# A change to a kernel

A Trainium2 kernel in Tile for eight cores. Each change is traced through the code before it is run; then its result is given, and at the end why.

## The inputs

From the reference program:

~~~python
D_MODEL = 1024
BATCH = 1
SEQ = 1024
DEPTH = 1
GLA_HEADS = 4
GLA_DK = 64
GLA_DV = 128
GLA_RANK = 16
GLA_TAU = 16.0
GLA_CHUNK = 16
DIFF_HEADS = 4
DIFF_DH = 64
DIFF_DV = 2 * DIFF_DH
Q_BLOCK = 128
ALIBI_MAX_BIAS = 8.0
D_FF = 2816
EPS = 1e-6
N_BRANCH = 2
N_MOD = 9
GLA_KW = GLA_HEADS * GLA_DK
GLA_VW = GLA_HEADS * GLA_DV
DIFF_QW = DIFF_HEADS * 2 * DIFF_DH
DIFF_VW = DIFF_HEADS * DIFF_DV
IN_SIZES = (GLA_KW, GLA_KW, GLA_VW, GLA_VW, GLA_RANK, DIFF_QW, DIFF_QW, DIFF_VW, N_BRANCH * D_MODEL)
IN_COLS = GLA_KW * 2 + GLA_VW * 2 + GLA_RANK + DIFF_QW * 2 + DIFF_VW + N_BRANCH * D_MODEL
kernel_name = "hybrid_gla_diffattn_macaron_adaln"
_drawn_inputs = setup_float32
def setup_float32(seed: int = 0) -> dict:
    key = jax.random.key(0)
    ks = jax.random.split(key, 24)
    L, D = DEPTH, D_MODEL
    nrm = jax.random.normal
    def gain(k, n):
        return 1.0 + 0.02 * nrm(k, (L, n), jnp.float32)
    return {
        "x": nrm(ks[0], (BATCH, SEQ, D), jnp.float32),
        "c": nrm(ks[1], (BATCH, D), jnp.float32),
        "w_ada": nrm(ks[2], (L, D, N_MOD * D), jnp.float32) * (0.5 * D ** -0.5),
        "b_ada": 0.02 * nrm(ks[3], (L, N_MOD * D), jnp.float32),
        "ffn1_norm": gain(ks[4], D),
        "ffn1_w_in": nrm(ks[5], (L, D, 2 * D_FF), jnp.float32) * D ** -0.5,
        "ffn1_w_out": nrm(ks[6], (L, D_FF, D), jnp.float32) * D_FF ** -0.5,
        "mix_norm": gain(ks[7], D),
        "w_in": nrm(ks[8], (L, D, IN_COLS), jnp.float32) * D ** -0.5,
        "gla_alpha_w2": nrm(ks[9], (L, GLA_RANK, GLA_KW), jnp.float32) * GLA_RANK ** -0.5,
        "gla_alpha_b": 0.1 * nrm(ks[10], (L, GLA_KW), jnp.float32),
        "gla_head_norm": gain(ks[11], GLA_DV),
        "diff_lq1": 0.1 * nrm(ks[12], (L, DIFF_DH), jnp.float32),
        "diff_lk1": 0.1 * nrm(ks[13], (L, DIFF_DH), jnp.float32),
        "diff_lq2": 0.1 * nrm(ks[14], (L, DIFF_DH), jnp.float32),
        "diff_lk2": 0.1 * nrm(ks[15], (L, DIFF_DH), jnp.float32),
        "diff_head_norm": gain(ks[16], DIFF_DV),
        "w_branch_a": nrm(ks[17], (L, GLA_VW, D), jnp.float32) * GLA_VW ** -0.5,
        "w_branch_b": nrm(ks[18], (L, DIFF_VW, D), jnp.float32) * DIFF_VW ** -0.5,
        "w_out": nrm(ks[19], (L, D, D), jnp.float32) * D ** -0.5,
        "ffn2_norm": gain(ks[20], D),
        "ffn2_w_in": nrm(ks[21], (L, D, 2 * D_FF), jnp.float32) * D ** -0.5,
        "ffn2_w_out": nrm(ks[22], (L, D_FF, D), jnp.float32) * D_FF ** -0.5,
        "final_norm": 1.0 + 0.02 * nrm(ks[23], (D,), jnp.float32),
    }
def setup_float32(seed=0):
    import zlib
    import numpy as np
    out = dict(_drawn_inputs(seed))
    spreads = {}
    factors = {'b_ada': 2.951,
     'ffn1_norm': 8.0,
     'mix_norm': 8.0,
     'gla_alpha_b': 8.0,
     'gla_head_norm': 23.342,
     'diff_lq1': 7.387,
     'diff_lk1': 3.125,
     'diff_lq2': 64.0,
     'diff_lk2': 6.233,
     'diff_head_norm': 64.0,
     'ffn2_norm': 30.442,
     'final_norm': 8.42}
    for name, (base, spread) in spreads.items():
        noise = np.random.default_rng([zlib.crc32(name.encode()), seed]).standard_normal(out[name].shape)
        drawn = base * np.exp(spread * noise) if base else spread * noise
        out[name] = __import__('jax').numpy.asarray(drawn.astype(out[name].dtype))
    for name, factor in factors.items():
        out[name] = (out[name] * factor).astype(out[name].dtype)
    return out
def setup_inputs():
    return {k: jnp.asarray(v).astype(jnp.bfloat16) for k, v in setup_float32(0).items()}
~~~

## The kernel

This version passes the check below. Parts that the changes do not touch are left out, as marked.

~~~python
import numpy as np
from concourse import mybir, bass
from concourse.libnrt import (
    TRN2_NUM_CORES_PER_NODE as NODE,
    PhysicalAddress,
    get_dma_mask_from_physical,
    logical_to_physical_core_id,
)
from concourse.kernels.custom_comms.operand import DstId, remote_transfer
BF = mybir.dt.bfloat16
HF = mybir.dt.float16
F32 = mybir.dt.float32
I16 = mybir.dt.int16
AF = mybir.ActivationFunctionType
OP = mybir.AluOpType
G = [list(range(8))]
SYNC = mybir.DependencyInfo(mybir.DependencyClass.Sync, mybir.DependencyReason.DATA)
EPS = 1e-6
LAM0 = 0.2
def input_shard_spec():
    return {
        "ffn1_w_out": (None, "hbm", None),
        "ffn2_w_out": (None, "hbm", None),
    }
def _table():
    t = np.zeros((8, 16), np.float32)
    for r in range(8):
        h, z = r // 2, r % 2
        t[r, 0:8] = [1.0 if m < r else 0.0 for m in range(8)]
        t[r, 8] = float(z == 0)
        t[r, 9] = float(z == 1)
        t[r, 10] = 128.0 * z
        t[r, 11] = 8.0 * 2.0 ** (-8.0 * (h + 1) / 4.0)
    return t
class Plan:
    def __init__(self, caps):
        self.caps, self.ops, self.users, self.tag = caps, [], {}, {}
    def op(self, fn, eng, deps=(), use=(), new=(), after=0):
        o = dict(fn=fn, eng=eng, deps=list(deps), use=list(use) + [n for _, n in new], new=[t for t, _ in new], after=after, id=len(self.ops))
        for t, n in new:
            self.tag[n] = t
        for n in o["use"]:
            self.users.setdefault(n, []).append(o["id"])
        o["names"] = [n for _, n in new]
        self.ops.append(o)
        return o
# ... lines 47 to 60 left out
        def tokens(tag, skip=()):
            out = []
            for n in live.get(tag, []):
                u = self.users[n]
                out.append(max(end[i] for i in u) if all(i in end for i in u) else float("inf"))
            return out
        def est(o, e):
            t = free.get(e, 0)
            for d in o["deps"]:
                t = max(t, end[d["id"]] + d["after"] + (70 if d["on"] == e else 200))
            for tag in set(o["new"]):
                need, busy = o["new"].count(tag), sorted(tokens(tag))
                spare = self.caps[tag] - need
                if len(busy) > spare:
                    t = max(t, busy[len(busy) - spare - 1] + 100)
            return t
# ... lines 77 to 102 left out
def kernel(tc, ins, outs):
    nc = tc.nc
    V, S, P, T = nc.vector, nc.scalar, nc.gpsimd, nc.tensor
# ... lines 106 to 111 left out
            def mask(a, b):
                pa = logical_to_physical_core_id(base + a, arm.node_id_4, trn_type="TRN2")
                pb = logical_to_physical_core_id(base + b, arm.node_id_4, trn_type="TRN2")
                return pb, get_dma_mask_from_physical(pa, pb)
# ... lines 116 to 133 left out
        def __init__(self, bufs):
            self.bufs = bufs
            self.ctx = tc.collective(replica_groups=G, shared_outs=[b for g in bufs for b in (g if isinstance(g, list) else [g])] + [dmy[:]], sems=len(bufs) + 1)
            self.cc = self.ctx.__enter__()
            self.passed = self.cc.remote_sem_update_broadcast(self.cc.sems[-1]).ins
        def cast(self, i, src, **how):
            cc = self.cc
            inc = cc.remote_dma_broadcast_einops(self.bufs[i], src, remote_sem=cc.sems[i], **how)
            cc.wait_inc(cc.sems[i], inc, acquire=[self.bufs[i]])
        def swap(self, i, src):
            cc = self.cc
            put(cc, cc.sems[i], lambda r: r ^ 1, lambda r: self.bufs[i], lambda r: src, [self.bufs[i]])
        def close(self):
            self.cc.wait_inc(self.cc.sems[-1], self.passed.remote_sem_inc(), acquire=[dmy[:]])
            self.ctx.__exit__(None, None, None)
        def to_root(self, i, slot, src):
            cc = self.cc
            put(cc, cc.sems[i], lambda r: 0 if r else None, slot, lambda r: src, self.bufs[i])
# ... lines 152 to 155 left out
    ):
        def big():
            return pp.tile([128, 2, 512], F32, name="big", tag="big", bufs=2)
        def sm(shape=(128, 512), dt=F32):
            return pp.tile(list(shape), dt, name="sm", tag="sm", bufs=4)
        def ring(shape):
            return sb.tile(list(shape), BF, name="w", tag="w", bufs=22)
        def s4(shape, dt=F32):
            return sb.tile(list(shape), dt, name="s4", tag="s4", bufs=4)
        def s2(shape, dt=BF):
            return sb.tile(list(shape), dt, name="s2", tag="s2", bufs=5)
        def st(n=8):
            return sb.tile([128, n], F32, name="st", tag="st", bufs=16)
        dmy = sb.tile([128, 8], F32, name="dmy")
        wada = ins["w_ada"]
        crow = sb.tile([8, 128], BF, name="crow")
        rows1 = sb.tile([24, 128], BF, name="rows1")
        rows2 = sb.tile([76, 128], BF, name="rows2")
        def vec(v, c0=0, n=None):
            v = v[0, :].rearrange("(a b) -> a b", b=128)
            return v if n is None else v[c0 : c0 + n, :]
        S.dma_start(out=crow[:], in_=vec(ins["c"]))
        S.dma_start(out=rows1[0:8, :], in_=vec(ins["ffn1_norm"]))
        S.dma_start(out=rows1[8:24, :], in_=vec(ins["b_ada"], 0, 16))
        x2 = sb.tile([128, 2, 1024], BF, name="x2", tag="X4a")
        nc.sync.dma_start(out=x2[:, 0, :], in_=ins["x"][0, bass.ds(pid * 128, 128), :])
        adaA = sb.tile([128, 8, 256], BF, name="adaA", tag="X4c")
# ... lines 183 to 186 left out
        def ld(out, in_):
            n = out.shape[1]
            h = max(1, n // 2)
            for k in range(0, n, h):
                i = nc.sync.dma_start(out=out[:, k : k + h], in_=in_[:, k : k + h])
                if len(flow) == 4:
                    tc.add_manual_dep(i.ins, adaA_dma.ins.name, SYNC, reason="dma window")
                win = 5 if len(flow) < 40 else 3
                if len(flow) >= win:
                    tc.add_manual_dep(i.ins, flow[-win].ins.name, SYNC, reason="dma window")
                flow.append(i)
        def ffn_in_piece(W, c):
            wd = 256 if c else 128
            c0 = max(0, c * 256 - 128)
            if c == 0:
                first = ring((128, 2, 8, 128))
                t = [first[:, 0], first[:, 1]]
            else:
                t = [ring((128, 8, 256))[:] for _ in range(2)]
            for gu in range(2):
                ld(out=t[gu], in_=W[0, :, bass.ds(z * 1408 + (gu * 2816 + c0), wd)].rearrange("(k p) f -> p k f", p=128))
            return t
        def load_rows(W, n):
            ts = []
            for c in range((n + 1) // 2):
                m = min(2, n - 2 * c)
                t = ring((128, m, 1024))
                ld(out=t[:], in_=W[0, c * 256 : c * 256 + m * 128, :].rearrange("(k p) f -> p k f", p=128))
                ts.append(t)
            return ts
        def load_cols(W, c0, n):
            ts = []
            for c in range(0, n, 256):
                t = ring((128, 8, 256))
                ld(out=t[:], in_=W[0, :, c0 + c : c0 + c + 256].rearrange("(k p) f -> p k f", p=128))
                ts.append(t)
            return ts
# ... lines 224 to 231 left out
        tab = sb.tile([128, 16], F32, name="tab")
# ... lines 233 to 235 left out
        w2b = sb.tile([16, 256], BF, name="w2b")
        nc.sync.dma_start(out=w2b[:], in_=ins["gla_alpha_w2"][0, :, :])
        lqk = sb.tile([128, 4, 64], BF, name="lqk")
# ... lines 239 to 248 left out
        ones = sb.tile([128, 128], BF, name="ones")
        mh = sb.tile([128, 8], F32, name="mh")
        epsc = sb.tile([128, 1], F32, name="epsc")
# ... lines 252 to 254 left out
        ident = sb.tile([128, 128], BF, name="ident")
        P.affine_select(out=ident[:], in_=ones[:], pattern=[[-1, 128]], compare_op=OP.is_equal, fill=0.0, base=0, channel_multiplier=1)
        identh = sb.tile([128, 128], HF, name="identh")
        V.tensor_copy(out=identh[:], in_=ident[:])
        cmask = sb.tile([128, 128], I16, name="cmask")
        ones16 = sb.tile([128, 128], I16, name="ones16")
        P.memset(ones16[:], 1)
        P.affine_select(out=cmask[:], in_=ones16[:], pattern=[[1, 128]], compare_op=OP.is_ge, fill=0.0, base=0, channel_multiplier=-1)
        def rstd(out, ssq, n, w):
            t = sb.tile([128, w], F32, name="rst%d" % w, tag="rst%d" % w, bufs=2)
            V.tensor_scalar(out=t[:], in0=ssq, scalar1=1.0 / n, scalar2=EPS, op0=OP.mult, op1=OP.add)
            P.tensor_tensor(out=out, in0=t[:], in1=mh[:, 0:w], op=OP.pow)
        def rstd_act(out, ssq, n):
            S.activation(out=out, in_=ssq, func=AF.Ln, scale=1.0 / n, bias=epsc[:])
            S.activation(out=out, in_=out, func=AF.Exp, scale=-0.5)
        pc = sm((128, 8), BF)
        T.transpose(pc[:, 0:8], crow[:], ident[0:8, 0:8])
        cact = sb.tile([128, 8], HF, name="cact")
        S.activation(out=cact[:], in_=pc[:, 0:8], func=AF.Silu)
        ssx = st(3)
        junk = s2((128, 1024))
        S.activation(out=junk[:], in_=x2[:, 0, :], func=AF.Square, accum_out=ssx[:, 0:1])
# ... lines 277 to 279 left out
        def warmup(n):
            for _ in range(n):
                T.matmul(warm[:, 0:128], ones[:], ones[:], start=True, stop=True)
        def busy(n):
            t = big()
            for _ in range(n):
                T.matmul(t[:, 0, 0:128], ones[:], ones[:], start=True, stop=True)
        warmup(24)
        cols1 = sb.tile([128, 24], F32, name="cols1")
        V.tensor_copy(out=cols1[:], in_=pc1[:, 0:24])
        modc = sb.tile([128, 72], F32, name="modc")
        gA = sb.tile([128, 8, 2], F32, name="gA")
        gB = sb.tile([128, 8, 7], F32, name="gB")
        def ada(wt, nt, dst):
            pm = sm((128, 8))
            for t in range(nt):
                for k in range(8):
                    T.matmul(pm[:, t : t + 1], wt[t // 2][:, k, (t % 2) * 128 : (t % 2) * 128 + 128], cact[:, k : k + 1], start=(k == 0), stop=(k == 7))
            mine = sb.tile([128, nt], F32, name="mine%d" % nt)
            V.tensor_copy(out=mine[:], in_=pm[:, 0:nt])
            link.cast(0, mine[:], repeat="R p f -> S p R f")
# ... lines 301 to 305 left out
        mine = sb.tile([128, 2], F32, name="mine2")
        V.tensor_copy(out=mine[:], in_=pm[:, 0:2])
        junk = s2((128, 1024))
        V.scalar_tensor_tensor(out=junk[:, 0:512], in0=x2[:, 1, 0:512], scalar=1.0, in1=x2[:, 1, 0:512], op0=OP.mult, op1=OP.mult, accum_out=ssx[:, 1:2])
        junk = s2((128, 1024))
        S.activation(out=junk[:, 0:512], in_=x2[:, 1, 512:1024], func=AF.Square, accum_out=ssx[:, 2:3])
        V.tensor_tensor(out=ssx[:, 1:2], in0=ssx[:, 1:2], in1=ssx[:, 2:3], op=OP.add)
        rx = st(2)
        t2_ = st(2)
        V.tensor_scalar(out=t2_[:, 0:2], in0=ssx[:, 0:2], scalar1=1.0 / 1024, scalar2=EPS, op0=OP.mult, op1=OP.add)
# ... lines 316 to 319 left out
        dgx = sb.tile([128, 2, 128], HF, name="dgx")
# ... lines 321 to 327 left out
        A1 = sb.tile([128, 8], F32, name="A1")
        V.tensor_tensor(out=modc[:, 0:16], in0=gA[:].rearrange("p a b -> p (a b)"), in1=cols1[:, 8:24], op=OP.add)
        V.scalar_tensor_tensor(out=A1[:], in0=modc[:, 8:16], scalar=1.0, in1=cols1[:, 0:8], op0=OP.add, op1=OP.mult)
        uT = sb.tile([128, 2, 8, 128], HF, name="uT", tag="uT")
# ... lines 332 to 337 left out
        recvb = [sb.tile([128, 4, 128], HF, name="recvb%d" % i) for i in range(2)]
        rcvA = [sb.tile([128, 8, 128], HF, name="rcvA%d" % i) for i in range(3)]
        kvg = sb.tile([128, 8, 130], F32, name="kvg", tag="X4c")
        rcvB = sb.tile([128, 8, 128], HF, name="rcvB")
        u3p = sb.tile([128, 1, 8, 128], BF, name="u3p")
        link = Link([gB[:], recvb[0][:], recvb[1][:], rcvA[0][:], rcvA[1][:], rcvA[2][:], kvg[:], rcvB[:], u3p[:, 0]])
        xT = sb.tile([128, 8, 128], BF, name="xT", tag="Y3")
        aT = sb.tile([128, 11, 256], HF, name="aT", tag="aT6")
        cols2 = sb.tile([128, 76], F32, name="cols2")
        w2 = sb.tile([16, 256], F32, name="w2")
        T8 = sb.tile([128, 1024], F32, name="T8", tag="X4b")
        P.iota(out=T8[:], pattern=[[1, 1024]], base=-768, channel_multiplier=-1, allow_small_or_imprecise_dtypes=True)
        P.tensor_scalar(out=T8[:], in0=T8[:], scalar1=tab[:, 10:11], scalar2=None, op0=OP.subtract)
        tm = s4((128, 1024))
        P.tensor_scalar(out=tm[:], in0=T8[:], scalar1=0.0, scalar2=-3e30, op0=OP.is_gt, op1=OP.mult)
        P.tensor_scalar(out=T8[:], in0=T8[:], scalar1=tab[:, 11:12], scalar2=None, op0=OP.mult)
        P.tensor_tensor(out=T8[:], in0=T8[:], in1=tm[:], op=OP.add)
        nm = sb.tile([128, 8], F32, name="nm")
        zz = sb.tile([128, 8], F32, name="zz")
        lp = sb.tile([128, 2, 64], F32, name="lp")
        ls = st(2)
        gz = sb.tile([128, 2], F32, name="gz")
        ggl = sb.tile([128, 1], F32, name="ggl")
# ... lines 361 to 381 left out
        def ffn_in_ft(uT, wi, dst, ft, toks, dt, scale):
# ... lines 383 to 389 left out
            sg = sb.tile([128, n * 128], dt, name="sg", tag="sg", bufs=3)
            S.activation(out=sg[:], in_=ps[:, 0, 0 : n * 128], func=AF.Silu)
            a, b = sg[:], ps[:, 1, 0 : n * 128]
            if n == 1:
                a, b = [t.rearrange("p (b t) -> p b t", b=2) for t in (a, b)]
            V.scalar_tensor_tensor(out=dst, in0=a, scalar=scale, in1=b, op0=OP.mult, op1=OP.mult)
        for ft in range(11):
            ffn_in_ft(uT, f1i, aT[:, ft, :], ft, slice(0, 2), HF, 0.125)
            misc(ft)
        V.tensor_tensor(out=modc[:, 16:72], in0=gB[:].rearrange("p a b -> p (a b)"), in1=cols2[:, 16:72], op=OP.add)
        gt1 = sb.tile([128, 8], F32, name="gt1")
        gt2 = sb.tile([128, 8], F32, name="gt2")
        gt3 = sb.tile([128, 8], F32, name="gt3")
        A2 = sb.tile([128, 8], F32, name="A2")
        A3 = sb.tile([128, 8], F32, name="A3")
        V.tensor_scalar(out=gt1[:], in0=modc[:, 16:24], scalar1=4.0, scalar2=None, op0=OP.mult)
        V.tensor_scalar(out=gt2[:], in0=modc[:, 40:48], scalar1=0.5, scalar2=None, op0=OP.mult)
        V.tensor_scalar(out=gt3[:], in0=modc[:, 64:72], scalar1=0.5, scalar2=None, op0=OP.mult)
        V.scalar_tensor_tensor(out=A2[:], in0=modc[:, 32:40], scalar=1.0, in1=cols2[:, 0:8], op0=OP.add, op1=OP.mult)
        V.scalar_tensor_tensor(out=A3[:], in0=modc[:, 56:64], scalar=1.0, in1=cols2[:, 8:16], op0=OP.add, op1=OP.mult)
        WI = ins["w_in"]
# ... lines 411 to 414 left out
        wga = sb.tile([128, 8, 16], BF, name="wga")
# ... lines 416 to 419 left out
        sendb = [sb.tile([128, 4, 128], HF, name="sendb%d" % i, tag="sb%d" % i) for i in range(2)]
        h1T = sb.tile([128, 8, 128], F32, name="h1T")
        def out_T(c, wt, rhs, nk):
            ps = sm((128, 4, 128))
            for i in range(4):
                for k in range(nk):
                    T.matmul(ps[:, i, :], wt[k // 2][:, k % 2, (4 * c + i) * 128 : (4 * c + i) * 128 + 128], rhs(k), start=(k == 0), stop=(k == nk - 1))
            return ps
        for c in range(2):
            o = out_T(c, f1o, lambda k: aT[:, k, 128:256], 11)
            for i in range(4):
                S.activation(out=sendb[c][:, i, :], in_=o[:, i, :], func=AF.Copy, scale=gt1[:, 4 * c + i : 4 * c + i + 1])
        S.preload_act_table_set("natural_log_exp_and_others")
        S.activation(out=ls[:, 0:2], in_=ls[:, 0:2], func=AF.Exp)
        nlam = sb.tile([128, 1], F32, name="nlam")
        V.tensor_scalar(out=nlam[:], in0=ls[:, 1:2], scalar1=ls[:, 0:1], scalar2=LAM0, op0=OP.subtract, op1=OP.subtract)
        isc = sb.tile([128, 1], F32, name="isc")
        S.activation(out=isc[:], in_=nlam[:], func=AF.Abs)
        V.tensor_scalar(out=isc[:], in0=isc[:], scalar1=1.0, scalar2=None, op0=OP.add)
        lw = sb.tile([128, 2], F32, name="lw")
        V.reciprocal(out=lw[:, 0:1], in_=isc[:])
        V.tensor_tensor(out=lw[:, 1:2], in0=lw[:, 0:1], in1=nlam[:], op=OP.mult)
        for g in range(2):
            link.swap(1 + g, sendb[g][:])
        def normed(hT, pssq, A, B, dst):
            r = sb.tile([128, 128], F32, name="rT", tag="rT", bufs=2)
            rstd_act(r[:], pssq[:, 0:128], 1024)
            tmp = s4((128, 8, 128))
            for i in range(8):
                V.scalar_tensor_tensor(out=tmp[:, i, :], in0=hT[:, i, :], scalar=A[:, i : i + 1], in1=r[:], op0=OP.mult, op1=OP.mult)
                if i in (2, 4, 6):
                    P.tensor_scalar(out=dst(i), in0=tmp[:, i, :], scalar1=B[:, i : i + 1], scalar2=None, op0=OP.add)
                else:
                    S.activation(out=dst(i), in_=tmp[:, i, :], func=AF.Identity, bias=B[:, i : i + 1])
        sq = s2((128, 8, 128))
        pssq = sm((128, 128))
        def resid(wt, rhs, nk, gate, res, dst):
# ... lines 457 to 468 left out
            busy(24)
        xr = s4((128, 8, 128))
        for g in range(2):
            P.tensor_tensor(out=xr[:, 4 * g : 4 * g + 4, :], in0=xT[:, 4 * g : 4 * g + 4, :], in1=recvb[g][:], op=OP.add)
        resid(f1o, lambda k: aT[:, k, 0:128], 11, gt1, xr, h1T)
        u2 = sb.tile([128, 8, 128], HF, name="u2", tag="Y1")
        normed(h1T, pssq, A2, modc[:, 24:32], lambda i: u2[:, i, :])
        pl = Plan({"sm": 4, "big": 2, "s4": 4, "s2": 5})
        X = {}
        def proj_pair(name, wt, deps=()):
            def f(e):
                X[name] = sm((128, 2, 128))
                for a in range(2):
                    for k in range(8):
                        T.matmul(X[name][:, a, :], wt[:, k, a * 128 : a * 128 + 128], u2[:, k, :], start=(k == 0), stop=(k == 7))
            return pl.op(f, {"PE": 1060}, deps, new=[("sm", name)])
        def proj_tok(name, wt):
            def f(e):
                X[name] = sm((128, 2, 128))
                for k in range(8):
                    T.matmul(X[name][:].rearrange("p a f -> p (a f)"), u2[:, k, :], wt[:, k, :], start=(k == 0), stop=(k == 7))
            return pl.op(f, {"PE": 1060}, (), new=[("sm", name)])
        def copy(out, in_, e, scale=None):
            if e == "ACT":
                if scale is None:
                    S.activation(out=out, in_=in_, func=AF.Copy)
                else:
                    S.activation(out=out, in_=in_, func=AF.Copy, scale=scale)
            elif scale is None:
                V.tensor_copy(out=out, in_=in_)
            else:
                V.tensor_scalar(out=out, in0=in_, scalar1=scale, scalar2=None, op0=OP.mult)
        srcA = [sb.tile([128, 8, 128], HF, name="srcA%d" % i, tag="srcA%d" % i) for i in range(3)]
        sv = [t[:].rearrange("p (h z) f -> p h z f", z=2) for t in srcA]
        net = []
        for i, w in enumerate((wdq, wdk, wdv)):
            ev = []
            for c in range(2):
                n = "d%d%d" % (i, c)
                m = (proj_tok if i == 2 else proj_pair)(n, w[c])
                ev.append(
                    pl.op(
# ... lines 511 to 517 left out
        gq = sb.tile([128, 2, 128], HF, name="gq")
        gk = sb.tile([128, 2, 128], HF, name="gk")
# ... lines 520 to 523 left out
        def f(e):
            X["ga"] = sm((16, 128))
            for k in range(8):
                T.matmul(X["ga"][:, 0:128], wga[:, k, :], u2[:, k, :], start=(k == 0), stop=(k == 7))
        m = pl.op(f, {"PE": 550}, (), new=[("sm", "ga")])
        gaT = sb.tile([16, 128], F32, name="gaT")
        m = pl.op(lambda e: copy(gaT[:], X["ga"][:, 0:128], e), {"ACT": 200, "DVE": 200}, [m], use=["ga"])
        def f(e):
            X["la"] = sm((128, 2, 128))
            for a in range(2):
                T.matmul(X["la"][:, a, :], w2[:, a * 128 : a * 128 + 128], gaT[:], start=True, stop=True)
        m = pl.op(f, {"PE": 500}, [m], new=[("sm", "la")])
        lx = sb.tile([128, 2, 128], F32, name="lx", tag="k1", bufs=4)
        la = sb.tile([128, 2, 128], F32, name="la", tag="k1", bufs=4)
        lmin = sb.tile([128, 2, 128], F32, name="lmin", tag="k1", bufs=4)
        lb = sb.tile([128, 2, 128], F32, name="lb")
        def f(e):
            for a in range(2):
                V.tensor_scalar(out=lx[:, a, :], in0=X["la"][:, a, :], scalar1=cols2[:, 72 + a : 73 + a], scalar2=None, op0=OP.add)
        m0 = pl.op(f, {"DVE": 520}, [m], use=["la"])
        m1 = pl.op(lambda e: S.activation(out=la[:], in_=lx[:], func=AF.Abs), {"ACT": 310}, [m0])
        m2 = pl.op(lambda e: V.tensor_scalar(out=lmin[:], in0=lx[:], scalar1=0.0, scalar2=None, op0=OP.min), {"DVE": 200}, [m0])
        m1 = pl.op(lambda e: S.activation(out=la[:], in_=la[:], func=AF.Exp, scale=-1.0), {"ACT": 310}, [m1])
        m1 = pl.op(lambda e: S.activation(out=la[:], in_=la[:], func=AF.Ln, bias=1.0), {"ACT": 310}, [m1])
        settab = pl.op(lambda e: S.preload_act_table_set("exp_and_others"), {"ACT": 1290}, [m1])
        bl16 = sb.tile([128, 2], F32, name="bl16")
        mid = sb.tile([128, 16], F32, name="mid")
        lbs = lb[:].rearrange("p a (i t) -> p (a i) t", t=16)
        def f(e):
            for a in range(2):
                V.tensor_tensor_scan(out=lb[:, a, :], data0=lmin[:, a, :], data1=la[:, a, :], initial=0.0, op0=OP.add, op1=OP.subtract)
            V.tensor_scalar(out=bl16[:], in0=lb[:, :, 127], scalar1=1.0 / 16, scalar2=None, op0=OP.mult)
            V.tensor_copy(out=mid[:], in_=lbs[:, :, 7])
        o_lb = pl.op(f, {"DVE": 900}, [m1, m2])
        gv = sb.tile([128, 4, 128], HF, name="gv")
# ... lines 559 to 563 left out
        def f(e):
            X["ek"] = sb.tile([128, 2, 128], F32, name="ek", tag="k1", bufs=4)
            for a in range(2):
                S.activation(out=X["ek"][:, a, :], in_=lb[:, a, :], func=AF.Exp, scale=-1.0 / 16, bias=bl16[:, a : a + 1])
        m = pl.op(f, {"ACT": 590}, [o_lb])
        kh = sb.tile([128, 2, 128], HF, name="kh")
        m = pl.op(lambda e: V.tensor_tensor(out=kh[:], in0=X["ek"][:], in1=gk[:], op=OP.mult), {"DVE": 340}, [m, o_gk])
        def f(e):
            X["pkt"] = sm((128, 2, 128), HF)
            for a in range(2):
                T.transpose(X["pkt"][:, a, :], kh[:, a, :], identh[:])
        m = pl.op(f, {"PE": 140}, [m], new=[("sm", "pkt")])
        khT = sb.tile([128, 2, 128], HF, name="khT")
        m = pl.op(lambda e: copy(khT[:], X["pkt"][:, 0:2, :], e), {"ACT": 270, "DVE": 200}, [m], use=["pkt"])
        def f(e):
            X["pkv"] = sm((128, 2, 128))
            for h in range(4):
                a, hh = h // 2, h % 2
                T.matmul(X["pkv"][hh * 64 : hh * 64 + 64, a, :], khT[:, a, hh * 64 : hh * 64 + 64], gv[:, h, :], start=True, stop=True)
        m = pl.op(f, {"PE": 270}, [m] + o_gv, new=[("sm", "pkv")])
        kvs = sb.tile([128, 130], F32, name="kvs")
        def f(e):
            V.tensor_copy(out=kvs[:, 0:128].bitcast(BF).rearrange("p (a f) -> p a f", a=2), in_=X["pkv"][:, 0:2, :])
            V.tensor_copy(out=kvs[:, 128:130], in_=lb[:, :, 127])
        m = pl.op(f, {"DVE": 410}, [m], use=["pkv"])
        o_kvg = pl.op(lambda e: link.cast(6, kvs[:], repeat="R p f -> S p R f"), {"POOL": 100}, [m], after=4000)
        kt = sb.tile([128, 2, 8, 128], BF, name="kt", tag="X4a")
        dks = [sb.tile([128, 8, 128], F32, name="dk_", tag="dk", bufs=2) for _ in range(2)]
        o_kt = []
        for a in range(2):
            def f(e, a=a):
                P.tensor_tensor(
                    out=dks[a][:],
                    in0=mid[:, a * 8 : a * 8 + 8].unsqueeze(2).to_broadcast([128, 8, 128]),
                    in1=lb[:, a, :].unsqueeze(1).to_broadcast([128, 8, 128]),
                    op=OP.subtract,
                )
            m = pl.op(f, {"POOL": 1900}, [o_lb])
            m = pl.op(lambda e, a=a: S.activation(out=dks[a][:], in_=dks[a][:], func=AF.Exp, scale=1.0 / 16), {"ACT": 950}, [m])
            m = pl.op(
                lambda e, a=a: V.scalar_tensor_tensor(
# ... lines 605 to 610 left out
        def f(e):
            X["dq"] = sb.tile([128, 16, 16], F32, name="dq_", tag="k1", bufs=4)
            V.tensor_tensor(out=X["dq"][:], in0=lbs, in1=mid[:].unsqueeze(2).to_broadcast([128, 16, 16]), op=OP.subtract)
        m = pl.op(f, {"DVE": 340}, [o_lb])
        m = pl.op(lambda e: S.activation(out=X["dq"][:], in_=X["dq"][:], func=AF.Exp, scale=1.0 / 16), {"ACT": 310}, [m])
        qt = sb.tile([128, 2, 128], BF, name="qt")
        flat = lambda t: t.rearrange("p a t -> p (a t)")
# ... lines 618 to 622 left out
        def f(e):
            X["eq"] = sb.tile([128, 2, 128], F32, name="eq", tag="k1", bufs=4)
            S.activation(out=X["eq"][:], in_=lb[:], func=AF.Exp, scale=1.0 / 16)
        m = pl.op(f, {"ACT": 310}, [o_lb])
        qh = sb.tile([128, 2, 128], BF, name="qh")
# ... lines 628 to 642 left out
        scm = sb.tile([128, 2, 2, 128], BF, name="scm")
        P.memset(scm[:], 0.0)
        def f(e):
            for hh in range(2):
                V.copy_predicated(
                    out=scm[:, hh], mask=cmask[:].unsqueeze(1).to_broadcast([128, 2, 128]), data=X["psc"][:, hh, 0:256].rearrange("p (a t) -> p a t", a=2)
                )
        o_scm = pl.op(f, {"DVE": 680}, [m], use=["psc"])
        cum = sb.tile([128, 2, 8], F32, name="cum")
        pre = sb.tile([128, 2], F32, name="pre")
        wst = sb.tile([128, 2, 8], F32, name="wst")
        def f(e):
            t8, t8b = [st(8), st(8)], [st(8), st(8)]
            for a in range(2):
                V.tensor_tensor_scan(out=cum[:, a, :], data0=kvg[:, :, 128 + a], data1=zz[:], initial=0.0, op0=OP.add, op1=OP.add)
            for a in range(2):
                V.scalar_tensor_tensor(out=t8[a][:], in0=kvg[:, :, 128 + a], scalar=1.0, in1=tab[:, 0:8], op0=OP.mult, op1=OP.mult, accum_out=pre[:, a : a + 1])
            for a in range(2):
                V.tensor_scalar(out=t8b[a][:], in0=cum[:, a, :], scalar1=-1.0, scalar2=pre[:, a : a + 1], op0=OP.mult, op1=OP.add)
            for a in range(2):
                V.tensor_tensor(out=t8b[a][:], in0=t8b[a][:], in1=tab[:, 0:8], op=OP.mult)
            for a in range(2):
                V.tensor_tensor(out=wst[:, a, :], in0=t8b[a][:], in1=nm[:], op=OP.add)
        m = pl.op(f, {"DVE": 1200}, [o_kvg])
        m = pl.op(lambda e: S.activation(out=wst[:], in_=wst[:], func=AF.Exp, scale=1.0 / 16), {"ACT": 110}, [m])
        qw = sb.tile([128, 2, 7, 128], BF, name="qw", tag="uT")
        o_qw = []
        for a in range(2):
            def f(e, a=a):
                eng = V if e == "DVE" else P
                eng.tensor_tensor(
                    out=qw[:, a, :, :],
                    in0=qh[:, a, :].unsqueeze(1).to_broadcast([128, 7, 128]),
                    in1=wst[:, a, 0:7].unsqueeze(2).to_broadcast([128, 7, 128]),
                    op=OP.mult,
                )
# ... lines 679 to 693 left out
        m = pl.op(f, {"PE": 2100}, o_qw + [o_scm], new=[("big", "pog")])
        ssg = st(4)
        ogv = lambda h: X["pog"][:, h % 2, (h // 2) * 128 : (h // 2) * 128 + 128]
        def f(e):
            for h in range(4):
                junk = sb.tile([128, 128], BF, name="junk", tag="junk", bufs=2)
                S.activation(out=junk[:], in_=ogv(h), func=AF.Square, accum_out=ssg[:, h : h + 1])
        m = pl.op(f, {"ACT": 1000}, [m], use=["pog"])
        rg = sb.tile([128, 4], F32, name="rg")
        rgt = sb.tile([128, 4], F32, name="rgt")
        m = pl.op(lambda e: V.tensor_scalar(out=rgt[:], in0=ssg[:, 0:4], scalar1=1.0 / 128, scalar2=EPS, op0=OP.mult, op1=OP.add), {"DVE": 70}, [m])
        m = pl.op(lambda e: P.tensor_tensor(out=rg[:], in0=rgt[:], in1=mh[:, 0:4], op=OP.pow), {"POOL": 950}, [m])
        ogn = sb.tile([128, 4, 128], HF, name="ogn", tag="ogn")
        def f(e):
            for h in range(4):
                copy(ogn[:, h, :], ogv(h), e, rg[:, h : h + 1])
        m = pl.op(f, {"ACT": 1000, "DVE": 1030}, [m], use=["pog"])
        def f(e):
            X["pyt"] = sm((128, 4, 128), HF)
            for h in range(4):
                T.transpose(X["pyt"][:, h, :], ogn[:, h, :], identh[:])
        o_pyt = pl.op(f, {"PE": 270}, [m], new=[("sm", "pyt")])
        gth = sb.tile([128, 4, 128], HF, name="gth", tag="gth")
        o_gs = []
        for c in range(2):
            n = "gr%d" % c
            m = proj_pair(n, wgr[c])
            m = pl.op(lambda e, c=c, n=n: S.activation(out=gth[:, 2 * c : 2 * c + 2, :], in_=X[n][:], func=AF.Tanh, scale=0.5), {"ACT": 310}, [m, settab], use=[n])
            o_gs.append(
                pl.op(
# ... lines 724 to 731 left out
        yaT = sb.tile([128, 4, 128], BF, name="yaT", tag="sb0")
# ... lines 733 to 735 left out
        gtT = sb.tile([128, 16, 128], HF, name="gtT")
        o_gt = []
        for i in range(8):
            n = "gt%d" % i
            m = proj_pair(n, wgt[i // 2][i % 2])
            o_gt.append(
                pl.op(lambda e, i=i, n=n: S.activation(out=gtT[:, 2 * i : 2 * i + 2, :], in_=X[n][:], func=AF.Tanh, scale=0.5), {"ACT": 310}, [m, settab], use=[n])
            )
        qs = sb.tile([128, 4, 128], HF, name="qs")
        qv = rcvA[0][:].rearrange("p (j z) f -> p j z f", z=2)
        def f(e):
            V.tensor_scalar(out=qs[:], in0=qv[:, :, 0, :], scalar1=tab[:, 8:9], scalar2=None, op0=OP.mult)
            V.scalar_tensor_tensor(out=qs[:], in0=qv[:, :, 1, :], scalar=tab[:, 9:10], in1=qs[:], op0=OP.mult, op1=OP.add)
        o_qs = pl.op(f, {"DVE": 1050}, [net[0]])
        o_B = []
        for j in (3, 2, 1, 0):
            nb = 2 * j + 2
            n = nb * 128
            mst, lst, rl = (sb.tile([128, 2], F32, name="%s%d" % (q, j)) for q in ("mst", "lst", "rl"))
            a = X[j] = {}
            def f(e, a=a, nb=nb, j=j):
                a["s"] = [big(), big()]
                for c in range(0, nb, 4):
                    for i in range(2):
                        w = min(4, nb - c)
                        T.matmul(
                            a["s"][i][:, c // 4, 0 : w * 128].rearrange("p (b f) -> p b f", f=128),
                            qs[i * 64 : i * 64 + 64, j, :],
                            rcvA[1][i * 64 : i * 64 + 64, c : c + w, :],
                            start=True,
                            stop=True,
                        )
            sc = pl.op(f, {"PE": 140 * nb // 2}, [o_qs, net[1]], new=[("big", "s%d0" % j), ("big", "s%d1" % j)])
            ex = []
            for i in range(2):
                def f(e, a=a, n=n, i=i, mst=mst, j=j):
                    a["sp%d" % i] = s4((128, 1024))
                    V.tensor_tensor_reduce(
                        out=a["sp%d" % i][:, 0:n],
                        in0=a["s"][i][:].rearrange("p a b -> p (a b)")[:, 0:n],
                        in1=T8[:, 768 - 256 * j : 1024],
                        scale=0.125,
                        scalar=-3e38,
                        op0=OP.add,
                        op1=OP.max,
                        accum_out=mst[:, i : i + 1],
                    )
                    V.tensor_scalar(out=mst[:, i : i + 1], in0=mst[:, i : i + 1], scalar1=-1.0, scalar2=None, op0=OP.mult)
                m = pl.op(f, {"DVE": 270 + 133 * nb}, [sc], use=["s%d%d" % (j, i)], new=[("s4", "sp%d%d" % (j, i))])
                def f(e, a=a, n=n, i=i, mst=mst, lst=lst):
                    a["p%d" % i] = s2((128, 1024))
                    S.activation(out=a["p%d" % i][:, 0:n], in_=a["sp%d" % i][:, 0:n], func=AF.Exp, bias=mst[:, i : i + 1], accum_out=lst[:, i : i + 1])
                ex.append(pl.op(f, {"ACT": 280 + 107 * nb}, [m], use=["sp%d%d" % (j, i)], new=[("s2", "p%d%d" % (j, i))]))
            def f(e, a=a, lst=lst, rl=rl):
                V.reciprocal(out=rl[:], in_=lst[:])
                V.tensor_tensor(out=rl[:], in0=rl[:], in1=lw[:], op=OP.mult)
                a["dg"] = sb.tile([128, 2, 128], HF, name="dga", tag="dga", bufs=2)
                for i in range(2):
                    V.tensor_scalar(out=a["dg"][:, i, :], in0=identh[:], scalar1=rl[:, i : i + 1], scalar2=None, op0=OP.mult)
            dg = pl.op(f, {"DVE": 600}, ex)
            ats = []
            for c in range(0, nb, 4):
                w = min(4, nb - c)
                pn = "pat%d%d" % (j, c)
                def f(e, a=a, c=c, w=w, pn=pn):
                    X[pn] = sm((128, 4, 128))
                    for b in range(w):
                        for i in range(2):
                            T.matmul(X[pn][:, b, :], a["p%d" % i][:, (c + b) * 128 : (c + b) * 128 + 128], a["dg"][:, i, :], start=(i == 0), stop=(i == 1))
                m = pl.op(f, {"PE": 133 * w}, [dg], use=["p%d0" % j, "p%d1" % j], new=[("sm", pn)])
                def f(e, a=a, c=c, w=w, pn=pn):
                    if c == 0:
                        a["at"] = s2((128, 8, 128))
                    copy(a["at"][:, c : c + w, :], X[pn][:, 0:w, :], e)
                ats.append(pl.op(f, {"ACT": 50 + 107 * w, "DVE": 70 + 133 * w}, [m] + ats, use=[pn] + (["at%d" % j] if c else []), new=[] if c else [("s2", "at%d" % j)]))
            def f(e, a=a, nb=nb, j=j):
                X["o%d" % j] = sm((128, 128))
                for b in range(nb):
                    T.matmul(X["o%d" % j][:, 0:128], a["at"][:, b, :], rcvA[2][:, b, :], start=(b == 0), stop=(b == nb - 1))
            m = pl.op(f, {"PE": 67 * nb}, ats + [net[2]], use=["at%d" % j], new=[("sm", "o%d" % j)])
            sj, rj = sb.tile([128, 1], F32, name="sj%d" % j), sb.tile([128, 1], F32, name="rj%d" % j)
            def f(e, j=j, sj=sj):
                junk = sb.tile([128, 128], BF, name="junk", tag="junk", bufs=2)
                S.activation(out=junk[:], in_=X["o%d" % j][:, 0:128], func=AF.Square, scale=isc[:], accum_out=sj[:])
            m = pl.op(f, {"ACT": 350}, [m], use=["o%d" % j])
            m = pl.op(lambda e, sj=sj: V.tensor_scalar(out=sj[:], in0=sj[:], scalar1=1.0 / 128, scalar2=EPS, op0=OP.mult, op1=OP.add), {"DVE": 70}, [m])
            m = pl.op(lambda e, sj=sj, rj=rj: P.tensor_tensor(out=rj[:], in0=sj[:], in1=mh[:, 0:1], op=OP.pow), {"POOL": 510}, [m])
            def f(e, j=j, rj=rj, a=a):
                a["on"] = sb.tile([128, 128], HF, name="on", tag="on", bufs=2)
                V.tensor_scalar(out=a["on"][:], in0=X["o%d" % j][:, 0:128], scalar1=rj[:], scalar2=isc[:], op0=OP.mult, op1=OP.mult)
            m = pl.op(f, {"DVE": 320}, [m], use=["o%d" % j])
            def f(e, j=j, a=a):
                X["t%d" % j] = sm((128, 128), HF)
                T.transpose(X["t%d" % j][:, 0:128], a["on"][:], identh[:])
            m = pl.op(f, {"PE": 70}, [m], new=[("sm", "t%d" % j)])
            def f(e, j=j):
                if "srcB" not in X:
                    X["srcB"] = sb.tile([128, 8, 128], HF, name="srcB", tag="srcA0")
                V.tensor_tensor(
                    out=X["srcB"][:, 2 * j : 2 * j + 2, :],
                    in0=X["t%d" % j][:, 0:128].unsqueeze(1).to_broadcast([128, 2, 128]),
                    in1=gz[:].unsqueeze(2).to_broadcast([128, 2, 128]),
                    op=OP.mult,
                )
            o_B.append(pl.op(f, {"DVE": 340}, [m], use=["t%d" % j]))
        netB = pl.op(lambda e: link.cast(7, X["srcB"][:], rearrange="R p S f -> S p R f"), {"POOL": 100}, o_B, after=2900)
        ybT = sb.tile([128, 4, 128], HF, name="ybT", tag="sb1")
        rv = rcvB[:].rearrange("p (h z) f -> p h z f", z=2)
        W = {}
        def f(e):
            W["a"] = load_rows(ins["w_branch_a"], 4)
            W["b"] = load_rows(ins["w_branch_b"], 4)
            W["o"] = load_rows(ins["w_out"], 8)
        o_ld = pl.op(f, {"SP": 100}, list(net) + o_gv + [o_gk, o_gq])
        o_yb = pl.op(lambda e: V.tensor_tensor(out=ybT[:], in0=rv[:, :, 0, :], in1=rv[:, :, 1, :], op=OP.add), {"DVE": 340}, [netB])
        o_t1 = []
        for br, yT, dep, tt in (("a", yaT, o_ya, "1"), ("b", ybT, o_yb, "2")):
            for c in range(2):
                n = "br%s%d" % (br, c)
                def f(e, br=br, yT=yT, c=c, n=n):
                    X[n] = sm((128, 4, 128))
                    for d in range(4):
                        dd = 4 * c + d
                        for h in range(4):
                            T.matmul(X[n][:, d, :], W[br][h // 2][:, h % 2, dd * 128 : dd * 128 + 128], yT[:, h, :], start=(h == 0), stop=(h == 3))
                m = pl.op(f, {"PE": 1060}, [dep, o_ld], new=[("sm", n)])
                g = 4 * c + (8 if br == "b" else 0)
                def f(e, tt=tt, c=c, g=g, n=n):
                    if tt not in X:
                        X[tt] = sb.tile([128, 8, 128], BF, name="tt" + tt, tag="srcA" + tt)
                    V.scalar_tensor_tensor(out=X[tt][:, 4 * c : 4 * c + 4, :], in0=gtT[:, g : g + 4, :], scalar=1.0, in1=X[n][:], op0=OP.add, op1=OP.mult)
# ... lines 867 to 874 left out
                else:
                    def f(e, c=c):
                        if "mix" not in X:
                            X["mix"] = sb.tile([128, 8, 128], BF, name="mixT", tag="dk", bufs=2)
                        sl = slice(4 * c, 4 * c + 4)
                        V.tensor_tensor(out=X["mix"][:, sl, :], in0=X["1"][:, sl, :], in1=X["2"][:, sl, :], op=OP.add)
                    pl.op(f, {"DVE": 340}, [m, o_t1[c]])
        pl.run()
# ... lines 883 to 886 left out
        fnb = sb.tile([128, 1024], BF, name="fnb")
        nc.sync.dma_start(out=fnb[:], in_=ins["final_norm"][:].partition_broadcast(128))
        S.preload_act_table_set("natural_log_exp_and_others")
        h2T = sb.tile([128, 8, 128], F32, name="h2T", tag="X4b")
        sq = s2((128, 8, 128))
        pssq = sm((128, 128))
        resid(wo, lambda k: mixT[:, k, :], 8, gt2, h1T, h2T)
        uT3 = sb.tile([128, 1, 8, 128], BF, name="uT3", tag="uT")
# ... lines 895 to 897 left out
        link.close()
        h2b = s2((128, 8, 128))
        h2t = sb.tile([128, 1024], BF, name="h2t", tag="Y4")
        g3b = sb.tile([128, 1024], F32, name="g3b", tag="dk", bufs=2)
        dgs = [sb.tile([128, 128], HF, name="dg%d" % d, tag="dg%d" % d) for d in range(4)]
        S.activation(out=h2b[:], in_=h2T[:], func=AF.Copy)
        def misc2(ft):
            if ft == 4:
                ph = sm((128, 8, 128), BF)
                for d in range(8):
                    T.transpose(ph[:, d, :], h2b[:, d, :], ident[:])
                S.activation(out=h2t[:], in_=ph[:].rearrange("p a b -> p (a b)"), func=AF.Copy)
            if ft in (5, 7):
                n = (ft - 5) // 2
                for d in range(4):
                    V.tensor_scalar(out=dgs[d][:], in0=identh[:], scalar1=gt3[:, n * 4 + d : n * 4 + d + 1], scalar2=None, op0=OP.mult)
            if ft in (6, 8):
                n = (ft - 6) // 2
                pg = sm((128, 512))
                for d in range(4):
                    T.matmul(pg[:, d * 128 : d * 128 + 128], ones[:], dgs[d][:], start=True, stop=True)
                S.activation(out=g3b[:, n * 512 : n * 512 + 512], in_=pg[:], func=AF.Copy)
        aT2 = sb.tile([128, 11, 2, 2, 64], BF, name="aT2", tag="aT6")
        for o in range(2):
            for ft in range(11):
                ffn_in_ft((uT3, u3p)[o], f2i, aT2[:, ft, :, o, :], ft, slice(0, 1), BF, 1.0)
                if o == 0:
                    misc2(ft)
        og = [[ring((128, 2, 1024)) for _ in range(2)] for _ in range(2)]
        for b in range(2):
            P.memset(og[b][0][:, 1:2, :], 0.0)
            P.memset(og[b][0][64:128, 0:1, :], 0.0)
            P.memset(og[b][1][:], 0.0)
        send2 = [sb.tile([128, 1024], BF, name="send2%d" % b, tag="Y1" if b else "Y3") for b in range(2)]
        recv2 = [[sb.tile([64, 512], BF, name="recv2%d%d" % (b, n), tag=("srcA1", "srcA2", "gth", "ogn")[2 * b + n]) for n in range(2)] for b in range(2)]
        h2m = sb.tile([64, 2, 1024], BF, name="h2m", tag="X4c")
        for b in range(2):
            nc.sync.dma_start(out=h2m[:, b, :], in_=h2t[b * 64 : b * 64 + 64, :])
        O = outs[0][0].rearrange("(t s q b p) f -> b t q p s f", t=2, s=2, q=2, b=2)
        f3s = [sb.tile([64, 1024], F32, name="f3%d" % b, tag="s4", bufs=4) for b in range(2)]
        fgs = [sb.tile([64, 1024], F32, name="fg%d" % b, tag="s4", bufs=4) for b in range(2)]
        def cols(n):
            return slice(n * 512, n * 512 + 512)
        def mm2(b, n):
            sl = cols(n)
            po = sm((128, 512))
            for ft in range(11):
                T.matmul(po[:], aT2[:, ft, b, :, :], f2o[ft // 2][:, ft % 2, sl], start=(ft == 0), stop=(ft == 10))
            V.tensor_tensor(out=send2[b][64:128, sl], in0=po[64:128, :], in1=g3b[64:128, sl], op=OP.mult)
            V.tensor_tensor(out=f3s[b][:, sl], in0=po[0:64, :], in1=g3b[0:64, sl], op=OP.mult)
            V.tensor_tensor(out=f3s[b][:, sl], in0=f3s[b][:, sl], in1=h2m[:, b, sl], op=OP.add)
            tail.swap(2 * b + n, send2[b][64:128, sl])
        ss2 = [st(2) for _ in range(2)]
        rst = [st(2) for _ in range(2)]
        def half(b, n, E):
            sl = cols(n)
            V.tensor_tensor(out=f3s[b][:, sl], in0=f3s[b][:, sl], in1=recv2[b][n][:], op=OP.add)
            junk = s2((128, 1024))
            S.activation(out=junk[0:64, 0:512], in_=f3s[b][:, sl], func=AF.Square, accum_out=ss2[b][0:64, n : n + 1])
            E.tensor_tensor(out=fgs[b][:, sl], in0=f3s[b][:, sl], in1=fnb[0:64, sl], op=OP.mult)
            if n == 0:
                V.tensor_scalar(out=rst[b][0:64, 0:1], in0=ss2[b][0:64, 0:1], scalar1=1.0 / 1024, scalar2=EPS, op0=OP.mult, op1=OP.add)
            else:
                V.scalar_tensor_tensor(out=rst[b][0:64, 0:1], in0=ss2[b][0:64, 1:2], scalar=1.0 / 1024, in1=rst[b][0:64, 0:1], op0=OP.mult, op1=OP.add)
                P.tensor_tensor(out=rst[b][0:64, 1:2], in0=rst[b][0:64, 0:1], in1=mh[0:64, 0:1], op=OP.pow)
        yos = [None, None]
        def scaled(b):
            yos[b] = s2((128, 1024))[0:64, :]
            for n in range(2):
                if b == 0 or n == 0:
                    S.activation(out=yos[b][:, cols(n)], in_=fgs[b][:, cols(n)], func=AF.Copy, scale=rst[b][0:64, 1:2])
                else:
                    V.tensor_scalar(out=yos[b][:, cols(n)], in0=fgs[b][:, cols(n)], scalar1=rst[b][0:64, 1:2], scalar2=None, op0=OP.mult)
        def send(b):
            tail.to_root(4 + b, lambda r: og[b][r // 4][(r % 2) * 64 : (r % 2) * 64 + 64, (r // 2) % 2, :], yos[b])
        def store(b):
            with tc.If(pid == 0):
                nc.sync.dma_start(out=O[b, 0, 0][:, 0], in_=yos[b])
                for t in range(2):
                    for q in range(2):
                        s0 = 0 if t or q else 1
                        nc.sync.dma_start(out=O[b, t, q][:, s0:2], in_=og[b][t][q * 64 : q * 64 + 64, s0:2, :])
        tail = Link([recv2[b][n][:] for b in range(2) for n in range(2)] + [[t[:] for t in og[b]] for b in range(2)])
        mm2(0, 0)
        mm2(0, 1)
        half(0, 0, V)
        mm2(1, 0)
        half(0, 1, P)
        scaled(0)
        half(1, 0, V)
        mm2(1, 1)
        send(0)
        store(0)
        half(1, 1, V)
        scaled(1)
        send(1)
        store(1)
        tail.close()
~~~

## The check

Each version is built for the chip and then run in the instruction-level simulator with its race detector on. The run must end, and the outputs must be finite and agree with the reference within bounds. A version can fail by a data race, a semaphore race, a deadlock, NaN or inf, wrong values, a read of memory that it has not written, or a refusal by the build. The simulator fills memory that was never written with NaN and refuses most reads of bytes that still belong to an earlier tile. Tile gives a tile its slot at its first write; tiles of one tag take their slots in the order in which the code first writes them, while other ready work may be reordered; a deadlock over slots is found when the kernel is built. The race detector takes semaphore waits and drains, with what follows from them, as order. Queue order serves between TensorE's matmuls and transposes, except in the row-tile case below; on another engine it does not order a compute instruction's write after an earlier compute instruction's read, whatever the distance. It also counts as data races, when nothing orders them, two engines on one PSUM bank and 32-partition quadrant, reads included; two matmuls from different row tiles of one tiling mode into one bank and quadrant; and two Pool instructions in which different Q7 cores both read or both write the same 16 partitions, the cores being counted from each operand's start partition. A wait on an engine's compute instruction covers its earlier compute instructions. Most reads of SBUF or PSUM bytes last written under another tensor's name are refused, padding included.

## Change 1, to the kernel above

~~~diff
--- before.py
+++ after.py
@@ -935,39 +935,31 @@
             nc.sync.dma_start(out=h2m[:, b, :], in_=h2t[b * 64 : b * 64 + 64, :])
         O = outs[0][0].rearrange("(t s q b p) f -> b t q p s f", t=2, s=2, q=2, b=2)
         f3s = [sb.tile([64, 1024], F32, name="f3%d" % b, tag="s4", bufs=4) for b in range(2)]
-        fgs = [sb.tile([64, 1024], F32, name="fg%d" % b, tag="s4", bufs=4) for b in range(2)]
+        fgs = [None, sb.tile([64, 1024], F32, name="fg1", tag="s4", bufs=4)]
         def cols(n):
             return slice(n * 512, n * 512 + 512)
-        def mm2(b, n):
+        ss2 = [st(2) for _ in range(2)]
+        rst = [st(2) for _ in range(2)]
+        yos = [s2((128, 1024))[0:64, :] for _ in range(2)]
+        def mm2(b, n, E):
             sl = cols(n)
             po = sm((128, 512))
             for ft in range(11):
                 T.matmul(po[:], aT2[:, ft, b, :, :], f2o[ft // 2][:, ft % 2, sl], start=(ft == 0), stop=(ft == 10))
             V.tensor_tensor(out=send2[b][64:128, sl], in0=po[64:128, :], in1=g3b[64:128, sl], op=OP.mult)
             V.tensor_tensor(out=f3s[b][:, sl], in0=po[0:64, :], in1=g3b[0:64, sl], op=OP.mult)
-            V.tensor_tensor(out=f3s[b][:, sl], in0=f3s[b][:, sl], in1=h2m[:, b, sl], op=OP.add)
             tail.swap(2 * b + n, send2[b][64:128, sl])
-        ss2 = [st(2) for _ in range(2)]
-        rst = [st(2) for _ in range(2)]
-        def half(b, n, E):
+            E.tensor_tensor(out=f3s[b][:, sl], in0=f3s[b][:, sl], in1=h2m[:, b, sl], op=OP.add)
+        def half(b, n):
             sl = cols(n)
             V.tensor_tensor(out=f3s[b][:, sl], in0=f3s[b][:, sl], in1=recv2[b][n][:], op=OP.add)
             junk = s2((128, 1024))
             S.activation(out=junk[0:64, 0:512], in_=f3s[b][:, sl], func=AF.Square, accum_out=ss2[b][0:64, n : n + 1])
-            E.tensor_tensor(out=fgs[b][:, sl], in0=f3s[b][:, sl], in1=fnb[0:64, sl], op=OP.mult)
-            if n == 0:
-                V.tensor_scalar(out=rst[b][0:64, 0:1], in0=ss2[b][0:64, 0:1], scalar1=1.0 / 1024, scalar2=EPS, op0=OP.mult, op1=OP.add)
-            else:
-                V.scalar_tensor_tensor(out=rst[b][0:64, 0:1], in0=ss2[b][0:64, 1:2], scalar=1.0 / 1024, in1=rst[b][0:64, 0:1], op0=OP.mult, op1=OP.add)
-                P.tensor_tensor(out=rst[b][0:64, 1:2], in0=rst[b][0:64, 0:1], in1=mh[0:64, 0:1], op=OP.pow)
-        yos = [None, None]
-        def scaled(b):
-            yos[b] = s2((128, 1024))[0:64, :]
-            for n in range(2):
-                if b == 0 or n == 0:
-                    S.activation(out=yos[b][:, cols(n)], in_=fgs[b][:, cols(n)], func=AF.Copy, scale=rst[b][0:64, 1:2])
-                else:
-                    V.tensor_scalar(out=yos[b][:, cols(n)], in0=fgs[b][:, cols(n)], scalar1=rst[b][0:64, 1:2], scalar2=None, op0=OP.mult)
+        def part(b):
+            V.tensor_scalar(out=rst[b][0:64, 0:1], in0=ss2[b][0:64, 0:1], scalar1=1.0 / 1024, scalar2=EPS, op0=OP.mult, op1=OP.add)
+        def rms(b):
+            V.scalar_tensor_tensor(out=rst[b][0:64, 0:1], in0=ss2[b][0:64, 1:2], scalar=1.0 / 1024, in1=rst[b][0:64, 0:1], op0=OP.mult, op1=OP.add)
+            P.tensor_tensor(out=rst[b][0:64, 1:2], in0=rst[b][0:64, 0:1], in1=mh[0:64, 0:1], op=OP.pow)
         def send(b):
             tail.to_root(4 + b, lambda r: og[b][r // 4][(r % 2) * 64 : (r % 2) * 64 + 64, (r // 2) % 2, :], yos[b])
         def store(b):
@@ -978,18 +970,25 @@
                         s0 = 0 if t or q else 1
                         nc.sync.dma_start(out=O[b, t, q][:, s0:2], in_=og[b][t][q * 64 : q * 64 + 64, s0:2, :])
         tail = Link([recv2[b][n][:] for b in range(2) for n in range(2)] + [[t[:] for t in og[b]] for b in range(2)])
-        mm2(0, 0)
-        mm2(0, 1)
-        half(0, 0, V)
-        mm2(1, 0)
-        half(0, 1, P)
-        scaled(0)
-        half(1, 0, V)
-        mm2(1, 1)
+        mm2(0, 0, P)
+        mm2(0, 1, P)
+        half(0, 0)
+        part(0)
+        mm2(1, 0, P)
+        half(0, 1)
+        rms(0)
+        half(1, 0)
+        mm2(1, 1, V)
+        P.scalar_tensor_tensor(out=yos[0], in0=f3s[0][:], scalar=rst[0][0:64, 1:2], in1=fnb[0:64, :], op0=OP.mult, op1=OP.mult)
         send(0)
         store(0)
-        half(1, 1, V)
-        scaled(1)
+        part(1)
+        half(1, 1)
+        for n in range(2):
+            V.tensor_tensor(out=fgs[1][:, cols(n)], in0=f3s[1][:, cols(n)], in1=fnb[0:64, cols(n)], op=OP.mult)
+        rms(1)
+        S.activation(out=yos[1][:, cols(0)], in_=fgs[1][:, cols(0)], func=AF.Copy, scale=rst[1][0:64, 1:2])
+        V.tensor_scalar(out=yos[1][:, cols(1)], in0=fgs[1][:, cols(1)], scalar1=rst[1][0:64, 1:2], scalar2=None, op0=OP.mult)
         send(1)
         store(1)
         tail.close()
~~~

### Trace

**1. Hunks in diff order.**
- `fgs[0]` becomes None. `fgs[1]` keeps name fg1, tag `s4`, [64,1024] F32.
- `ss2`, `rst` (tag `st`) and both `yos` (tag `s2`, rows 0:64) are declared earlier. The `yos` tiles now come from one comprehension.
- `mm2` takes `E`. The residual add of `h2m` moves after `tail.swap` and runs on Pool for (0,0), (0,1), (1,0), and on Vector for (1,1).
- `half` loses its product by `fnb` and its rst arithmetic, which become `part` and `rms`.
- `scaled` is removed. `yos[0]` is one Pool `scalar_tensor_tensor` over [64,1024]. `yos[1]` stays as two halves, ACT then Vector.
- The call order changes. Links, semaphore indices 0 to 5 and PSUM tiles `po` (tag `sm`) do not.

**2. Does the moved add put a PSUM operand on Pool?** The two readers of `po` are `in0=po[64:128, :]` and `in0=po[0:64, :]`, both still on V. The moved line reads `f3s[b][:, sl]` and `h2m[:, b, sl]`, both made by `sb.tile`. Pool therefore touches SBUF only. The dtypes are F32 and BF into F32. The code already runs Pool `tensor_tensor` with BF and HF inputs into F32 (`xr`), and the removed `half(0, 1, P)` ran F32 by BF. Shapes are [64,512] on all three operands, starting at partition 0.

**3. Order of accesses to `f3s`.** Trip (0,0): V writes f3s[0][:,0:512] from PSUM, Pool reads and rewrites it, then `half(0,0)` has V add `recv2[0][0]` in place and ACT square it. Could V's second add overtake Pool? Both instructions name the same tile bytes, and these are ordinary tile accesses, so the dependency tracker gives V a wait on Pool and Pool a wait on V. Trip (0,1) does the same on columns 512:1024. Trip (1,0) uses f3s[1][:,0:512], again on Pool. Trip (1,1) has the mult and the add both on V, with `half(1,1)` following on V. That same-engine read-after-write needs a semaphore according to the Trainium skill's VectorE page; it is the same kind of tracked tile edge, so it receives one.

**4. Does the swap still send finished data?** `tail.swap(2 * b + n, send2[b][64:128, sl])` reads `send2`, written by the preceding V line. The add moved behind it touches only `f3s` rows 0:64 and `h2m`. No byte of the sent buffer changes after the swap is issued.

**5. Can a Pool add behind a swap close a cycle?** The body of `put` is left out, so the engine that issues and waits is not known from here. Taking the worst case, with issue and wait both on Pool in code order: Pool does swap 0, add(0,0), swap 1, add(0,1), swap 2, add(1,0), pow, swap 3, stt, root put. Add(0,0) waits only for V's mult, which waits for matmuls and `g3b`. None of these waits on the partner core. Swap 0's wait needs the partner's swap 0, which has only such local work before it. Swaps 1 to 3 follow the same way. pow(0) needs ss2[0][:,0:2], which needs recv2[0][0] and [0][1], meaning swaps 0 and 1, both earlier. No instruction waits on a later swap.

**6. rst arithmetic.** `part(0)` reads ss2[0][:,0:1], written by `accum_out` in `half(0,0)` just before. `rms(0)` reads column 1 after `half(0,1)` and adds the earlier rst column 0, so EPS enters once. `part(1)` stands before `half(1,1)`: is its input written? It reads only ss2[1][:,0:1], and `n=0` of `b=1` ran as `half(1,0)`, earlier in the code. `rms(1)` follows `half(1,1)`. All four reads have an earlier writer, and the value is ss/1024 + EPS to the power in `mh`, as before.

**7. The new Pool instruction.** `P.scalar_tensor_tensor(out=yos[0], in0=f3s[0][:], scalar=rst[0][0:64, 1:2], in1=fnb[0:64, :], ...)`. Shapes are [64,1024] for out and both inputs, with a [64,1] F32 scalar; all start at partition 0 and lie in SBUF. Both column halves of f3s[0] are final, since `half(0,0)` and `half(0,1)` precede it. Its value, (f3s·r)·fnb in BF, equals the old (f3s·fnb)·r up to rounding. Is the form legal on Pool? Elsewhere in the printed code it appears only on V; Pool runs `tensor_scalar` with pointer scalars (`tab[:, 10:11]`) and `tensor_tensor`. The Trainium skill does not say that Pool lacks it; the quadrant refusal it describes needs differing start partitions, which do not occur. This stays the one unproved operand rule.

**8. Pool cores.** rst[0][:,1:2] is written by a Pool pow on 0:64 and read by the Pool stt on 0:64. The Trainium skill's GPSIMD page gives core k partitions 16k to 16k+15; both instructions start at partition 0, so each core reads what it wrote. The adds into f3s also start at 0. No two cores meet on one row group, and the RAW edge gets its wait anyway.

**9. Slots in `s2` (5).** First writes in code order after `h2b`: junk(0,0), junk(0,1), junk(1,0), yos0, junk(1,1), yos1. Declaring `yos` earlier takes no slot, since a slot is given at first write. Each junk frees after its Square. yos0 frees after its send and store, with four slots left for junk(1,1) and yos1. No first write waits on a later tile.

**10. Slots in `s4` (4) and `st` (16).** The `s4` order is f3s0, f3s1, fg1, one fewer than before. `st` has the same four tiles, written ss2[0], rst[0], ss2[1], rst[1]. Earlier users have ended by then.

**11. `yos` reads.** `send(0)` and `store(0)` read rows 0:64, all 1024 columns, written by the single stt. `send(1)` reads columns 0:512 from ACT and 512:1024 from V. `fgs[1]` is written for n = 0 and 1 by V from f3s[1] after `half(1,1)`, before either reader. `fgs[0]` has no remaining reader: `scaled` is gone and the new lines index only `fgs[1]`. The names `E`, `part` and `rms` are all defined before their calls.

**12. Waits that left with removed blocks.** Removed `fgs[0]` work carried edges V/Pool to ACT. The new chain, ACT Square to V part/rms to Pool pow to Pool stt to put, carries its own. The later `half(1,1)` writes only f3s[1], so the stt's read of f3s[0] meets no later writer; the last `s4` tile takes a free slot.

**13. Weighing.** No race, cycle, unwritten read or altered value follows from the printed lines. The riskiest new access is the Pool `scalar_tensor_tensor`; its data is closed by `half(0, 1)` and `rms(0)` standing before it, and its legality is supported by uniform start partitions and SBUF-only operands. The forecast is a pass, with a build refusal of that instruction as the main remaining risk.

Verdict before the run: it passes the check (chance of passing: 82 in 100).

### Result

The version was refused by the build.

~~~text
ValueError: I-9873: Engine Pool is invalid for TensorScalarPtr instruction. Must be DVE. A scalar_tensor_tensor runs only on the Vector engine (DVE), and the compiler refuses the program. Use nc.vector.scalar_tensor_tensor
~~~

## Trying a fix

Step 7 named this form as its one unproved operand rule. The build refuses `P.scalar_tensor_tensor(out=yos[0], ...)`: its TensorScalarPtr instruction must be on DVE, not Pool. No other printed line issues it on Pool. The repair can supply a legal engine; Vector keeps the fused product in one instruction.

~~~diff
--- before.py
+++ after.py
@@ -980,5 +980,5 @@
         half(1, 0)
         mm2(1, 1, V)
-        P.scalar_tensor_tensor(out=yos[0], in0=f3s[0][:], scalar=rst[0][0:64, 1:2], in1=fnb[0:64, :], op0=OP.mult, op1=OP.mult)
+        V.scalar_tensor_tensor(out=yos[0], in0=f3s[0][:], scalar=rst[0][0:64, 1:2], in1=fnb[0:64, :], op0=OP.mult, op1=OP.mult)
         send(0)
         store(0)
~~~

Vector already runs this form with a pointer scalar, and all operands start at partition 0 in SBUF. The Vector line now waits for Pool's pow, which needs only swaps 0 and 1, so no cycle arises; slots and values stay the same. The remaining risk is a second fault in the reordered tail that the refusal hid, such as a race or a wait over the moved adds. None is found in the printed lines, so a pass is likely. Chance of passing: 88 in 100.

The patched version passed the check.

The run confirms that the engine alone was refused; nothing was run on a chip. The patch cures the fault and gives up only the placement of this work on Pool, so it joins Vector's queue. The forecast's pow "needs only swaps 0 and 1" holds only among the swaps: it also needs the matmuls, the `h2m` DMA and, through `u3p`, the earlier `link`. No other printed place needs mending.

## Why change 1 failed

The build's message gives the cause: a `scalar_tensor_tensor` runs only on the Vector engine, and change 1 issued one on Pool. Whether an engine accepts an instruction form is a separate question from whether its operands are legal. Before the change, `b = 0` used only accepted pairings: `tensor_tensor` on Vector and Pool for the product by `fnb`, then `S.activation` for the scale. The Pool residual adds in `mm2` remain in the patched version, so they were not the fault.

On a chip. The build refuses this version, so no program exists and nothing reaches a chip.

The trace in hindsight. Step 7 reached the right line and asked the right question, "Is the form legal on Pool?", but left it open under the name of an operand rule. Step 13 named a refusal by the build as the main remaining risk, yet counted the instruction as "supported by uniform start partitions and SBUF-only operands". Those facts answer a different question: the quadrant refusal concerns operands, not which engine has the instruction. The lack of a known refusal was in effect taken as permission.

The printed code pointed the other way. Pool is given `tensor_tensor`, `tensor_scalar`, `memset`, `iota` and `affine_select`, while every other printed `scalar_tensor_tensor` is on `V`. The `tensor_scalar` lines with `tab[:, 10:11]` cited there are another call, which the build accepts on Pool, so they vouch for nothing about the fused one. Elementwise work placed on Pool elsewhere, such as the `xr` adds and the `i in (2, 4, 6)` lines of `normed`, is written in the two plain forms.

Step 5 assumed a worst case in which the swap waits hold Pool; by default `cc.wait_inc` executes nothing and holds no engine, so if `put`, whose body is left out, waits in that way, the conclusion stands more easily. Some of its supporting statements are false, though. Add(0,0) also waits for the DMA that fills `h2m`. The work before swap 0 is not all local either, because the matmuls read both `o` halves of `aT2` and the `o = 1` half is computed from `u3p`, a receive buffer of the earlier `link`. That earlier exchange does not depend on any swap of `tail`, so it adds no cycle, and the patched version ran to its end. Step 12's statement that `half(1,1)` "writes only f3s[1]" is also false: it writes a `junk` tile and `ss2[1]` too, but it does not write `f3s[0]`, so the conclusion there holds.

To carry over. When a change moves or fuses work onto another engine, check that this exact instruction is accepted on that engine, not just that its operands are; a fused `scalar_tensor_tensor` is refused on Pool though `tensor_tensor` and `tensor_scalar` run there.
